# A change to a kernel

A Trainium2 kernel in Tile. Each change is traced through the code before it is run; then its result is given, and at the end why.

## The inputs

From the reference program:

~~~python
D_MODEL = 1024
BATCH = 1
SEQ = 256
DEPTH = 2
DEC_BATCH = 1
DEC_SEQ = 512
PAST_LEN = 128
N_MIXERS = 2
N_A_LAYERS = (DEPTH + 1) // 2
N_B_LAYERS = DEPTH // 2
HEAD_DIM = 64
ROPE_THETA = 10000.0
RMS_EPS = 1e-6
BLOCK = 128
A_HEADS = D_MODEL // HEAD_DIM
A_KV_HEADS = A_HEADS // 4
A_GROUP = A_HEADS // A_KV_HEADS
A_Q_DIM = A_HEADS * HEAD_DIM
A_KV_DIM = A_KV_HEADS * HEAD_DIM
A_IN_DIM = A_Q_DIM + 2 * A_KV_DIM
WINDOW = 128
A_SPAN = BLOCK + 2 * WINDOW
B_HEADS = D_MODEL // (2 * HEAD_DIM)
B_QK_DIM = B_HEADS * 2 * HEAD_DIM
B_V_DIM = B_HEADS * 2 * HEAD_DIM
B_IN_DIM = 2 * B_QK_DIM + B_V_DIM
D_FF = int(math.ceil(8 * D_MODEL / 3 / 256) * 256)
kernel_name = "hybrid_swa_sink_diffattn_encoder"
_drawn_inputs = setup_inputs
def setup_inputs(seed: int = 0) -> dict:
    key = jax.random.key(seed)
    ks = jax.random.split(key, 20)
    f32 = jnp.float32
    def w(k, shape, fan_in):
        return jax.random.normal(k, shape, f32) * (fan_in ** -0.5)
    def gain(k, shape):
        return 1.0 + 0.05 * jax.random.normal(k, shape, f32)
    return {
        "x_prompt": jax.random.normal(ks[0], (BATCH, SEQ, D_MODEL), f32),
        "x_sample": jax.random.normal(ks[1], (DEC_BATCH, DEC_SEQ, D_MODEL), f32),
        "norm_mix_pre": gain(ks[2], (DEPTH, D_MODEL)),
        "norm_mix_post": gain(ks[3], (DEPTH, D_MODEL)),
        "norm_ffn_pre": gain(ks[4], (DEPTH, D_MODEL)),
        "norm_ffn_post": gain(ks[5], (DEPTH, D_MODEL)),
        "a_w_in": w(ks[6], (N_A_LAYERS, D_MODEL, A_IN_DIM), D_MODEL),
        "a_w_o": w(ks[7], (N_A_LAYERS, A_Q_DIM, D_MODEL), A_Q_DIM),
        "a_sinks": jax.random.normal(ks[8], (N_A_LAYERS, A_HEADS), f32),
        "b_w_in": w(ks[9], (N_B_LAYERS, D_MODEL, B_IN_DIM), D_MODEL),
        "b_w_o": w(ks[10], (N_B_LAYERS, B_V_DIM, D_MODEL), B_V_DIM),
        "b_lambda_q1": 0.1 * jax.random.normal(ks[11], (N_B_LAYERS, HEAD_DIM), f32),
        "b_lambda_k1": 0.1 * jax.random.normal(ks[12], (N_B_LAYERS, HEAD_DIM), f32),
        "b_lambda_q2": 0.1 * jax.random.normal(ks[13], (N_B_LAYERS, HEAD_DIM), f32),
        "b_lambda_k2": 0.1 * jax.random.normal(ks[14], (N_B_LAYERS, HEAD_DIM), f32),
        "b_subln": gain(ks[15], (N_B_LAYERS, 2 * HEAD_DIM)),
        "ffn_w_gate_up": w(ks[16], (DEPTH, D_MODEL, 2 * D_FF), D_MODEL),
        "ffn_w_down": w(ks[17], (DEPTH, D_FF, D_MODEL), D_FF),
    }
def setup_inputs(seed=0):
    import zlib
    import numpy as np
    out = dict(_drawn_inputs(seed))
    spreads = {}
    factors = {'a_sinks': 8.0, 'b_lambda_k2': 3.644}
    for name, (base, spread) in spreads.items():
        noise = np.random.default_rng([zlib.crc32(name.encode()), seed]).standard_normal(out[name].shape)
        drawn = base * np.exp(spread * noise) if base else spread * noise
        out[name] = __import__('jax').numpy.asarray(drawn.astype(out[name].dtype))
    for name, factor in factors.items():
        out[name] = (out[name] * factor).astype(out[name].dtype)
    return out
~~~

## The kernel

This version passes the check below. Parts that the changes do not touch are left out, as marked.

~~~python
import math
from contextlib import ExitStack
import concourse.bass as bass
import concourse.tile as tile
from concourse import mybir
from concourse._compat import with_exitstack
from concourse.masks import make_identity
F32 = mybir.dt.float32
F32R = mybir.dt.float32r
BF16 = mybir.dt.bfloat16
AF = mybir.ActivationFunctionType
ALU = mybir.AluOpType
AX = mybir.AxisListType
PSUM = bass.MemoryType.PSUM
P = 128
D = 1024
KT = D // P
HD = 64
# ... lines 19 to 23 left out
NT = 6
HALF = 384
EPS = 1e-6
MASK = -3.0e38
LAMBDA_INIT = 0.8 - 0.6 * math.exp(-0.3)
PHASES = (range(0, 6), range(6, 12), range(12, 18), range(18, 22))
def seq_of(t):
    for first, n in SEQS:
        if first <= t < first + n:
            return first, n
    raise ValueError(t)
# ... lines 35 to 54 left out
):
    nc = tc.nc
    const = ctx.enter_context(tc.tile_pool(name="const", bufs=1))
    dram = ctx.enter_context(tc.tile_pool(name="dram", bufs=1, space=bass.MemoryType.DRAM))
# ... lines 59 to 61 left out
    hpool = ctx.enter_context(tc.tile_pool(name="hpool", bufs=1))
    scr = ctx.enter_context(tc.tile_pool(name="scr", bufs=3))
    small = ctx.enter_context(tc.tile_pool(name="small", bufs=8))
    ps = ctx.enter_context(tc.tile_pool(name="ps", bufs=8, space=PSUM))
    def bank(name):
        return ps.tile([P, 512], F32, tag="ps", name=name)
# ... lines 68 to 74 left out
    for name, step, mult in (("mask_l", 1, -1), ("mask_r", -1, 1)):
# ... lines 76 to 81 left out
        masks.append(m)
    cos_sb = const.tile([P, 4, HD], F32, name="cos_sb")
    sin_sb = const.tile([P, 4, HD], F32, name="sin_sb")
    mhalf = const.tile([P, 8], F32, name="mhalf")
    nc.vector.memset(mhalf, -0.5)
    sink = const.tile([P, 16], F32, name="sink")
    nsink = const.tile([P, 16], F32, name="nsink")
    subl = const.tile([P, 1], F32, name="subl")
    nlam = const.tile([P, 1], F32, name="nlam")
    def small_inputs():
        nc.scalar.dma_start(out=cos_sb, in_=cos)
        nc.scalar.dma_start(out=sin_sb, in_=sin)
        nc.scalar.dma_start(out=sink, in_=sinks.partition_broadcast(P))
        nc.scalar.dma_start(out=subl, in_=subln.rearrange("(p o) -> p o", o=1))
# ... lines 96 to 102 stand in the diff
        nc.vector.tensor_reduce(out=lsum, in_=lprod, axis=AX.X, op=ALU.add)
        lexp = const.tile([P, 2], F32, name="lexp")
        nc.scalar.activation(out=lexp, in_=lsum, func=AF.Exp)
        nc.vector.scalar_tensor_tensor(
            out=nlam, in0=lexp[:, 1:2], scalar=-LAMBDA_INIT, in1=lexp[:, 0:1],
            op0=ALU.add, op1=ALU.subtract,
        )
    slabs = []
    for gi in range(4):
        slabs += [(wa[gi, i], 768) for i in range(4)]
    slabs += [(wo[0, n2, i], 1024) for n2 in range(2) for i in range(4)]
    def ffn_slabs(layer):
# ... lines 115 to 128 left out
    def fetch(upto):
        while state["dma"] < min(upto, len(slabs)):
            i = state["dma"]
            src, n = slabs[i]
# ... lines 133 to 136 left out
    def prepare(upto):
        while state["split"] < min(upto, len(slabs)):
            i = state["split"]
            fetch(i + 1)
            raw, n = raws.pop(i), slabs[i][1]
            hi = wpool.tile([P, 1024], F32R, tag="whi", name=f"whi{i}", bufs=RING)
            lo = wpool.tile([P, 1024], F32R, tag="wlo", name=f"wlo{i}", bufs=RING)
            nc.scalar.copy(out=hi[:, :n], in_=raw[:, :n])
            nc.vector.tensor_tensor(
                out=lo[:, :n], in0=raw[:, :n], in1=hi.bitcast(F32)[:, :n], op=ALU.subtract)
            parts[i] = hi, lo
            state["split"] += 1
            fetch(i + 1 + RAW)
# ... lines 150 to 154 left out
    def free(n_live):
        prepare(state["used"] - n_live + RING)
    def split(hi, lo, src):
        nc.scalar.copy(out=hi, in_=src)
        nc.vector.tensor_tensor(out=lo, in0=src, in1=hi.bitcast(F32), op=ALU.subtract)
# ... lines 160 to 170 left out
    def releasing(steps, n):
        out = []
        for i, s in enumerate(steps):
            out.append(s)
            if (i + 1) % (len(steps) // n) == 0:
                out.append(lambda live=n - 1 - i // (len(steps) // n): free(live))
        return out
    def weave(a, b):
        na, nb = len(a), len(b)
        ia = ib = 0
        while ia < na or ib < nb:
            if ib >= nb or (ia < na and ia * nb <= ib * na):
                a[ia]()
                ia += 1
# ... lines 185 to 205 stand in the diff
        return g
    h_hi = [hpool.tile([P, KT, HALF], F32R, name=f"hhi{i}") for i in range(2)]
    h_lo = [hpool.tile([P, KT, HALF], F32R, name=f"hlo{i}") for i in range(2)]
    def htile(t, k):
        half, at = t // 3, (t % 3) * P
        return h_hi[half][:, k, at:at + P], h_lo[half][:, k, at:at + P]
    x_in = [xp[t * P:(t + 1) * P, :] if t < 2 else xs[(t - 2) * P:(t - 1) * P, :] for t in range(NT)]
    x_out = [yp[t * P:(t + 1) * P, :] if t < 2 else ys[(t - 2) * P:(t - 1) * P, :] for t in range(NT)]
    x_at = [x_in]
    for i in range(3):
        x_at.append([dram.tile([P, D], F32, name=f"xd{i}_{t}") for t in range(NT)])
    x_at.append(x_out)
    def load_x(sub, t):
        x = xpool.tile([P, D], F32, tag="x", name=f"x{sub}_{t}")
        nc.sync.dma_start(out=x, in_=x_at[sub][t])
        return x
    def transposes(src, t, name, scale=None):
        half, at = t // 3, (t % 3) * P
        def step(b):
            tp = bank(f"tp_{name}_{b}")
            for j in range(4):
                k = 4 * b + j
                nc.tensor.transpose(tp[:, j * P:(j + 1) * P], src[:, k * P:(k + 1) * P], ident)
            v = tp.rearrange("p (k n) -> p k n", k=4)
            h4 = h_hi[half][:, 4 * b:4 * b + 4, at:at + P]
            l4 = h_lo[half][:, 4 * b:4 * b + 4, at:at + P]
            if scale is None:
                split(h4, l4, v)
            else:
                nc.scalar.activation(out=h4, in_=v, func=AF.Copy, scale=scale)
                nc.vector.scalar_tensor_tensor(
# ... lines 237 to 249 stand in the diff
        t2 = ap.tile([P, n, HD], F32, tag="rope2", name=f"r2_{name}", bufs=1)
        h = HD // 2
        nc.vector.tensor_tensor(
            out=t1[:, :n], in0=src, in1=cos_sb[:, pos:pos + 1, :].broadcast_to([P, n, HD]), op=ALU.mult)
        nc.vector.tensor_tensor(
            out=t2[:, :n, :h], in0=src[:, :, h:], in1=sin_sb[:, pos:pos + 1, :h].broadcast_to([P, n, h]), op=ALU.mult)
        nc.vector.tensor_tensor(
            out=t2[:, :n, h:], in0=src[:, :, :h], in1=sin_sb[:, pos:pos + 1, h:].broadcast_to([P, n, h]), op=ALU.mult)
        nc.vector.tensor_tensor(out=dst, in0=t1[:, :n], in1=t2[:, :n], op=ALU.add)
    def column_blocks(taken, width):
        return [tuple(w[:, j * width:(j + 1) * width] for w in s) for s in taken for j in range(2)]
    def out_unit(t, wk, o, n2, name):
        pm = bank(name)
        steps = product_steps(pm, [(htile(t, k), wk[k]) for k in range(KT)])
        if t == NT - 1:
            steps = releasing(steps, 4)
        return steps + [lambda: nc.scalar.copy(out=o[t][:, n2 * 512:(n2 + 1) * 512], in_=pm)]
    def mixer_a(gp, g_next, first_steps):
        with ExitStack() as st:
            ap = st.enter_context(tc.tile_pool(name="apool", bufs=1))
            o = [ap.tile([P, D], F32, name=f"oa{t}") for t in range(NT)]
            kh, kl, vv, q, wk = {}, {}, {}, {}, {}
            pending = {}
            def unit(i):
                gi, t = divmod(i, NT)
                first, n = seq_of(t)
                if t == 0:
                    wk[gi] = column_blocks(take(4), HALF)
                    free(4)
                pm = bank(f"pqa_{i}")
                steps = product_steps(pm[:, :HALF], [(htile(t, k), wk[gi][k]) for k in range(KT)])
                if t == NT - 1:
                    steps = releasing(steps, 4)
                def end():
                    if t == first:
                        vv[gi, first] = ap.tile([P, n, HD], F32, tag=f"v{first}", name=f"va{gi}_{first}", bufs=2)
# ... lines 286 to 292 stand in the diff
                        out=sp[:, 0:4, 1], in0=qk[:, 0:4], in1=sp.bitcast(F32)[:, 0:4, 0], op=ALU.subtract)
                    nc.vector.tensor_tensor(
                        out=sp[:, 5], in0=qk[:, 4:5].broadcast_to([P, 2, HD]), in1=sp.bitcast(F32)[:, 4], op=ALU.subtract)
                    def turn():
                        if t == first:
                            kh[gi, first] = ap.tile([P, n * P], F32R, tag=f"kh{first}", name=f"kha{gi}_{first}")
                            kl[gi, first] = ap.tile([P, n * P], F32R, tag=f"kl{first}", name=f"kla{gi}_{first}")
                        q[i] = ap.tile([P, 4, P], F32R, tag="q", name=f"qa{i}", bufs=4)
                        tq, tk = ps.tile([P, 512], F32R, tag="ps", name=f"tqa{i}"), ps.tile([P, 512], F32R, tag="ps", name=f"tka{i}")
                        at = slice((t - first) * P, (t - first + 1) * P)
                        for j in range(2):
                            nc.tensor.transpose(tk[:, j * P:(j + 1) * P], sp[:, 4 + j].rearrange("p a d -> p (a d)"), ident_r)
                        for j in range(4):
# ... lines 306 to 312 stand in the diff
            def score(i, j):
                gi, t = divmod(i, NT)
                first, n = seq_of(t)
# ... lines 316 to 326 stand in the diff
                nc.tensor.matmul(s, q[i][:, j], kl[gi, first][:, keys], start=False, stop=not (left or right))
                if left:
                    nc.tensor.matmul(s[:, :P], ident_b, masks[0], start=False, stop=not right)
                if right:
                    nc.tensor.matmul(s[:, (nk - 1) * P:], ident_b, masks[1], start=False, stop=True)
# ... lines 332 to 384 stand in the diff
                    fill = first_steps.pop(i, []) + unit(i)
                else:
# ... lines 387 to 427 stand in the diff
            o = [ap.tile([P, D], F32, name=f"ob{t}") for t in range(NT)]
            ssh = [ap.tile([P, 8], F32, name=f"ssh{t}") for t in range(NT)]
            kk, vv, q, wk = {}, {}, {}, {}
            pending = {}
            def unit(i):
                h, t = divmod(i, NT)
                first, n = seq_of(t)
                if t == 0:
                    wk[h] = column_blocks(take(4), HALF)
                    free(4)
                pm = bank(f"pqb_{i}")
                steps = product_steps(pm[:, :HALF], [(htile(t, k), wk[h][k]) for k in range(KT)])
                if t == NT - 1:
                    steps = releasing(steps, 4)
                def end():
# ... lines 443 to 451 stand in the diff
                    nc.vector.tensor_tensor(
                        out=sp[:, 0:2, 1], in0=qk[:, 0:2], in1=sp.bitcast(F32)[:, 0:2, 0], op=ALU.subtract)
                    nc.vector.tensor_tensor(
                        out=sp[:, 4:6], in0=k2, in1=sp.bitcast(F32)[:, 2:4], op=ALU.subtract)
                    def turn():
                        if t == first:
                            kk[h, first] = ap.tile([P, 4, n * P], F32R, tag=f"k{first}", name=f"kb{h}_{first}")
                        q[i] = ap.tile([P, 2, P], F32R, tag="q", name=f"qb{i}", bufs=5)
                        tq, tk = ps.tile([P, 512], F32R, tag="ps", name=f"tqb{i}"), ps.tile([P, 512], F32R, tag="ps", name=f"tkb{i}")
                        at = slice((t - first) * P, (t - first + 1) * P)
                        for j in range(4):
                            nc.tensor.transpose(tk[:, j * P:(j + 1) * P], sp[:, 2 + j].rearrange("p a d -> p (a d)"), ident_r)
                        for j in range(2):
                            nc.tensor.transpose(tq[:, j * P:(j + 1) * P], sp[:, j].rearrange("p a d -> p (a d)"), ident_r)
                        nc.scalar.copy(out=kk[h, first][:, :, at], in_=tk.bitcast(F32).rearrange("p (k n) -> p k n", k=4))
                        nc.vector.tensor_copy(out=q[i].rearrange("p h n -> p (h n)"), in_=tq.bitcast(F32)[:, :256])
                    pending[i] = turn
                return steps + [end]
            blocks = {}
            def score(i):
                h, t = divmod(i, NT)
# ... lines 473 to 478 stand in the diff
                    nc.tensor.matmul(s, q[i][:, c], kk[h, first][:, 2 + c], start=False, stop=True)
# ... lines 480 to 486 stand in the diff
                    es.append(e)
                rden = small.tile([P, 2], F32, tag="rden", name=f"rden{i}")
                nc.vector.reciprocal(out=rden, in_=den)
                rho = small.tile([P, 1], F32, tag="rho", name=f"rho{i}")
                nc.vector.scalar_tensor_tensor(
                    out=rho, in0=rden[:, 1:2], scalar=den[:, 0:1], in1=nlam, op0=ALU.mult, op1=ALU.mult)
                a = es[0]
                nc.vector.scalar_tensor_tensor(
                    out=a[:, :n * P], in0=es[1][:, :n * P], scalar=rho, in1=es[0][:, :n * P],
                    op0=ALU.mult, op1=ALU.add)
                blocks[i] = a, rden
            aTs = {}
            def turn_e(i):
                first, n = seq_of(i % NT)
                a, _ = blocks[i]
                tp = bank(f"tpa{i}")
                for c in range(n):
                    nc.tensor.transpose(tp[:, c * P:(c + 1) * P], a[:, c * P:(c + 1) * P], ident)
                aT = ap.tile([P, 512], F32, tag="eT", name=f"aT{i}", bufs=2)
                nc.scalar.copy(out=aT[:, :n * P], in_=tp[:, :n * P])
                aTs[i] = aT
            def values(i):
                h, t = divmod(i, NT)
                first, n = seq_of(t)
                _, rden = blocks.pop(i)
                aT = aTs.pop(i)
                po = bank(f"pob{i}")
                for c in range(n):
                    nc.tensor.matmul(
                        po[:, :P], aT[:, c * P:(c + 1) * P], vv[h, first][:, c],
                        start=(c == 0), stop=(c == n - 1))
                oh = o[t][:, h * P:(h + 1) * P]
# ... lines 519 to 525 stand in the diff
                out = []
                if new is not None:
                    out.append(lambda: score(new))
                if len(order) >= 2 and order[-2] is not None:
                    out.append(lambda i=order[-2]: turn_e(i))
                if len(order) >= 3 and order[-3] is not None:
                    out.append(lambda i=order[-3]: values(i))
                return out
# ... lines 534 to 567 stand in the diff
            fp = st.enter_context(tc.tile_pool(name=f"fpool{layer}", bufs=1))
            y = [fp.tile([P, D], F32, name=f"yf{layer}_{t}") for t in range(NT)]
            act, ws, live = {}, {}, [0]
            def gate_up(c, half):
                if half == 0:
                    act[c] = (fp.tile([P, NT * P], F32R, tag="ahi", name=f"ahi{layer}_{c}", bufs=6),
                              fp.tile([P, NT * P], F32R, tag="alo", name=f"alo{layer}_{c}", bufs=6))
                    ws[c] = take(2)
                    live[0] += 2
                    free(live[0])
                a_hi, a_lo = act[c]
                cols = slice(half * HALF, (half + 1) * HALF)
                outs = []
                for w, nm in zip(ws[c], "gu"):
                    pm = bank(f"p{nm}{layer}_{c}_{half}")
                    products(pm[:, :HALF], [
                        (tuple(v[:, k * P:(k + 1) * P] for v in w),
                         (h_hi[half][:, k, :], h_lo[half][:, k, :])) for k in range(KT)])
                    outs.append(pm[:, :HALF])
                    if half == 1:
                        live[0] -= 1
                        free(live[0])
                sg = fp.tile([P, HALF], F32, tag="sg", name=f"sg{layer}_{c}_{half}", bufs=2)
                nc.scalar.activation(out=sg, in_=outs[0], func=AF.Silu)
# ... lines 592 to 598 stand in the diff
                    c0, c1 = chunks[:2]
                    run = [(c0, 0), (c1, 0), (c0, 1), (c1, 1)] + [(c, h) for c in chunks[2:] for h in range(2)]
                else:
                    run = [(c, h) for c in chunks for h in range(2)]
                for n, (c, h) in enumerate(run):
                    for s in first_steps.pop(n, []):
                        s()
                    gate_up(c, h)
                last = pi == len(PHASES) - 1
                def down(t, n2, wk):
                    cols = slice(n2 * 512, (n2 + 1) * 512)
                    pm = bank(f"pd{layer}_{pi}_{n2}_{t}")
                    products(pm, [
                        (tuple(v[:, t * P:(t + 1) * P] for v in act[c]), wk[i]) for i, c in enumerate(chunks)])
                    if pi == 0:
                        nc.scalar.copy(out=y[t][:, cols], in_=pm)
                    else:
                        nc.vector.tensor_tensor(out=y[t][:, cols], in0=pm, in1=y[t][:, cols], op=ALU.add)
                n_w = len(chunks) // 2
                if not last:
                    for n2 in range(2):
                        wk = column_blocks(take(n_w), 512)
                        free(n_w)
                        for t in range(NT):
                            down(t, n2, wk)
                        free(0)
# ... lines 625 to 666 stand in the diff
    c = np.ascontiguousarray
    out = {}
    out["xp"] = c(f("x_prompt").reshape(256, D))
    out["xs"] = c(f("x_sample").reshape(512, D))
    out["g_pre"] = c(np.stack([f("norm_mix_pre")[0], f("norm_ffn_pre")[0], f("norm_mix_pre")[1], f("norm_ffn_pre")[1]]))
    out["g_post"] = c(np.stack([f("norm_mix_post")[0], f("norm_ffn_post")[0], f("norm_mix_post")[1], f("norm_ffn_post")[1]]))
    def groups(w, n):
        return c(w.reshape(4, 2, P, n, HALF).transpose(3, 0, 2, 1, 4).reshape(n, 4, P, 2 * HALF))
    w = f("a_w_in")[0]
    q, k, v = w[:, :1024].reshape(D, 4, 256), w[:, 1024:1280].reshape(D, 4, 64), w[:, 1280:].reshape(D, 4, 64)
    out["wa"] = groups(np.concatenate([q, k, v], axis=2), 4)
    w = f("b_w_in")[0]
    q, k, v = (w[:, i * 1024:(i + 1) * 1024].reshape(D, 8, 128) for i in range(3))
    out["wb"] = groups(np.concatenate([q, k, v], axis=2), 8)
    def halves(w):
        nk = w.shape[0] // 256
# ... lines 683 to 716 left out
~~~

## The check

Each version is built for the chip and then run in the instruction-level simulator with its race detector on. The run must end, and the outputs must be finite and agree with the reference within bounds. A version can fail by a data race, a semaphore race, a deadlock, NaN or inf, wrong values, a read of memory that it has not written, or a refusal by the build. The simulator fills memory that was never written with NaN and refuses most reads of bytes that still belong to an earlier tile. Tile gives a tile its slot at its first write; tiles of one tag take their slots in the order in which the code first writes them, while other ready work may be reordered; a deadlock over slots is found when the kernel is built.

## Change 1, to the kernel above

~~~diff
--- before.py
+++ after.py
@@ -96,7 +96,7 @@
         lam_in = const.tile([P, 4, HD], F32, name="lam_in")
         nc.scalar.dma_start(out=lam_in, in_=lams.partition_broadcast(P))
         nc.vector.tensor_scalar(out=nsink, in0=sink, scalar1=-1.0, scalar2=None, op0=ALU.mult)
-        nc.vector.tensor_scalar(out=subl, in0=subl, scalar1=1.0 - LAMBDA_INIT, scalar2=None, op0=ALU.mult)
+        nc.vector.tensor_scalar(out=subl, in0=subl, scalar1=(1.0 - LAMBDA_INIT) * P ** 0.5, scalar2=None, op0=ALU.mult)
         lprod = const.tile([P, 2, HD], F32, name="lprod")
         nc.vector.tensor_tensor(out=lprod, in0=lam_in[:, 0:2, :], in1=lam_in[:, 2:4, :], op=ALU.mult)
         lsum = const.tile([P, 2], F32, name="lsum")
@@ -185,21 +185,20 @@
             else:
                 b[ib]()
                 ib += 1
-    def rstd(ss, n, name):
+    def rstd(ss, eps, name):
         w = ss.shape[1]
-        v = small.tile([P, 8], F32, tag="var", name=f"var_{name}")
-        nc.vector.tensor_scalar(out=v[:, :w], in0=ss, scalar1=1.0 / n, scalar2=EPS, op0=ALU.mult, op1=ALU.add)
         r = small.tile([P, 8], F32, tag="rstd", name=f"rstd_{name}")
-        nc.gpsimd.tensor_tensor(out=r[:, :w], in0=v[:, :w], in1=mhalf[:, :w], op=ALU.pow)
+        nc.gpsimd.scalar_tensor_tensor(
+            out=r[:, :w], in0=ss, scalar=eps, in1=mhalf[:, :w], op0=ALU.add, op1=ALU.pow)
         return r[:, :w]
-    def normed(src, g, name, y=None):
-        if y is None:
-            y = scr.tile([P, D], F32, tag="y", name=f"y_{name}")
+    def row_rstd(src, junk, name):
         ss = small.tile([P, 1], F32, tag="ss", name=f"ss_{name}")
-        nc.scalar.activation(out=y, in_=src, func=AF.Square, accum_out=ss)
-        r = rstd(ss, D, name)
+        nc.scalar.activation(out=junk, in_=src, func=AF.Square, scale=D ** -0.5, accum_out=ss)
+        return rstd(ss, EPS, name)
+    def scaled(y, src, r, g):
         nc.vector.scalar_tensor_tensor(out=y, in0=src, scalar=r, in1=g, op0=ALU.mult, op1=ALU.mult)
-        return y
+    def new_y(name):
+        return scr.tile([P, D], F32, tag="y", name=f"y_{name}")
     def gain(src, tag, name):
         g = gpool.tile([P, D], F32, tag=tag, name=f"{tag}{name}")
         nc.scalar.dma_start(out=g, in_=src.partition_broadcast(P))
@@ -237,13 +236,40 @@
                     out=l4, in0=v, scalar=scale, in1=h4.bitcast(F32), op0=ALU.mult, op1=ALU.subtract)
         return [lambda: step(0), lambda: step(1)]
     def finish(sub, t, m, x, gp, g):
-        y = normed(m, gp, f"post{sub}_{t}")
-        nc.vector.tensor_tensor(out=x, in0=x, in1=y, op=ALU.add)
-        nc.sync.dma_start(out=x_at[sub + 1][t], in_=x)
+        y = new_y(f"{sub}_{t}")
+        r = {}
+        def stage_a():
+            r[0] = row_rstd(m, y, f"post{sub}_{t}")
+        def stage_b():
+            scaled(y, m, r[0], gp)
+            nc.vector.tensor_tensor(out=x, in0=x, in1=y, op=ALU.add)
+            nc.sync.dma_start(out=x_at[sub + 1][t], in_=x)
+            if g is not None:
+                r[1] = row_rstd(x, y, f"pre{sub + 1}_{t}")
+        def stage_c():
+            scaled(y, x, r[1], g)
+        def stage_d():
+            for s in transposes(y, t, f"h{sub + 1}_{t}"):
+                s()
+        return [stage_a, stage_b] + ([stage_c, stage_d] if g is not None else [])
+    def staged(sub, units, m, gp, g):
+        st = {}
+        for t in range(NT):
+            x = load_x(sub, t)
+            units[t][0]()
+            if t >= 2 and g is not None:
+                st[t - 2][2]()
+            if t >= 1:
+                st[t - 1][1]()
+            units[t][1]()
+            if t >= 2 and g is not None:
+                st[t - 2][3]()
+            st[t] = finish(sub, t, m[t], x, gp, g)
+            st[t][0]()
         if g is None:
+            st[NT - 1][1]()
             return []
-        y = normed(x, g, f"pre{sub + 1}_{t}", y)
-        return transposes(y, t, f"h{sub + 1}_{t}")
+        return [st[NT - 2][2], st[NT - 1][1], st[NT - 2][3], st[NT - 1][2], st[NT - 1][3]]
     def rope(ap, dst, src, n, t, name):
         pos = t - seq_of(t)[0]
         t1 = ap.tile([P, n, HD], F32, tag="rope1", name=f"r1_{name}", bufs=1)
@@ -286,7 +312,7 @@
                     nc.scalar.copy(out=vv[gi, first][:, t - first], in_=pm[:, 320:384])
                     qk = ap.tile([P, 5, HD], F32, tag="qk", name=f"qk{i}", bufs=2)
                     rope(ap, qk, pm[:, :320].rearrange("p (n d) -> p n d", d=HD), 5, t, f"a{i}")
-                    sp = ap.tile([P, 6, 2, HD], F32R, tag="sp", name=f"sp{i}", bufs=1)
+                    sp = ap.tile([P, 6, 2, HD], F32R, tag="sp", name=f"sp{i}", bufs=2)
                     nc.scalar.copy(out=sp[:, 0:4, 0], in_=qk[:, 0:4])
                     nc.scalar.copy(out=sp[:, 4], in_=qk[:, 4:5].broadcast_to([P, 2, HD]))
                     nc.vector.tensor_tensor(
@@ -306,7 +332,7 @@
                             nc.tensor.transpose(tq[:, j * P:(j + 1) * P], sp[:, j].rearrange("p a d -> p (a d)"), ident_r)
                         nc.scalar.copy(out=kh[gi, first][:, at], in_=tk.bitcast(F32)[:, 0:P])
                         nc.scalar.copy(out=kl[gi, first][:, at], in_=tk.bitcast(F32)[:, P:2 * P])
-                        nc.vector.tensor_copy(out=q[i].rearrange("p h n -> p (h n)"), in_=tq.bitcast(F32))
+                        nc.scalar.copy(out=q[i].rearrange("p h n -> p (h n)"), in_=tq.bitcast(F32))
                     pending[i] = turn
                 return steps + [end]
             blocks = {}
@@ -316,11 +342,6 @@
                 k0, k1 = max(first, t - 1), min(first + n, t + 2)
                 nk = k1 - k0
                 keys = slice((k0 - first) * P, (k1 - first) * P)
-                if j == 0:
-                    negm = small.tile([P, 4], F32, tag="negm", name=f"negm{i}")
-                    den = small.tile([P, 4], F32, tag="den", name=f"den{i}")
-                    blocks[i] = negm, den, []
-                negm, den, es = blocks[i]
                 s = bank(f"sc{i}_{j}")[:, :nk * P]
                 left, right = k0 < t, k1 > t + 1
                 nc.tensor.matmul(s, q[i][:, j], kh[gi, first][:, keys], start=True, stop=False)
@@ -332,53 +353,62 @@
                 mx = small.tile([P, 1], F32, tag="mx", name=f"mx{i}_{j}")
                 nc.vector.tensor_reduce(out=mx, in_=s, axis=AX.X, op=ALU.max)
                 h = gi * 4 + j
+                negm = small.tile([P, 1], F32, tag="negm", name=f"negm{i}_{j}")
                 nc.vector.tensor_scalar(
-                    out=negm[:, j:j + 1], in0=mx, scalar1=-HD ** -0.5, scalar2=nsink[:, h:h + 1],
-                    op0=ALU.mult, op1=ALU.min)
-                e = ap.tile([P, 384], F32, tag="e", name=f"e{i}_{j}", bufs=4)
+                    out=negm, in0=mx, scalar1=-HD ** -0.5, scalar2=nsink[:, h:h + 1], op0=ALU.mult, op1=ALU.min)
+                if j % 2 == 0:
+                    e2[0] = new_y(f"e{i}_{j}")
+                e = e2[0][:, j % 2 * 512:j % 2 * 512 + nk * P]
+                den = small.tile([P, 2], F32, tag="den", name=f"den{i}_{j}")
                 nc.scalar.activation(
-                    out=e[:, :nk * P], in_=s, func=AF.Exp, bias=negm[:, j:j + 1], scale=HD ** -0.5,
-                    accum_out=den[:, j:j + 1])
-                es.append(e)
+                    out=e, in_=s, func=AF.Exp, bias=negm, scale=HD ** -0.5, accum_out=den[:, 0:1])
+                nc.scalar.activation(out=den[:, 1:2], in_=negm, func=AF.Exp, bias=sink[:, h:h + 1])
+                blocks[i, j] = e, den
+            e2 = {}
+            def normalize(i, j):
+                e, den = blocks[i, j]
+                nc.vector.tensor_tensor(out=den[:, 0:1], in0=den[:, 0:1], in1=den[:, 1:2], op=ALU.add)
+                nc.vector.reciprocal(out=den[:, 0:1], in_=den[:, 0:1])
+                nc.vector.tensor_scalar(out=e, in0=e, scalar1=den[:, 0:1], scalar2=None, op0=ALU.mult)
             eTs = {}
             def turn_e(i, j):
-                t = i % NT
-                first, n = seq_of(t)
-                nk = min(first + n, t + 2) - max(first, t - 1)
-                e = blocks[i][2][j]
+                e, _ = blocks.pop((i, j))
+                nk = e.shape[1] // P
                 tp = bank(f"tpe{i}_{j}")
                 for c in range(nk):
                     nc.tensor.transpose(tp[:, c * P:(c + 1) * P], e[:, c * P:(c + 1) * P], ident)
-                eT = ap.tile([P, 384], F32, tag="eT", name=f"eT{i}_{j}", bufs=3)
-                nc.scalar.copy(out=eT[:, :nk * P], in_=tp[:, :nk * P])
-                eTs[i, j] = eT
-            pos = {}
-            def values(i, j):
+                if j == 0:
+                    eTs[i] = ap.tile([P, 3, 2, 2, P], F32, tag="eT", name=f"eT{i}", bufs=2)
+                nc.scalar.copy(
+                    out=eTs[i][:, :nk, j % 2, j // 2], in_=tp[:, :nk * P].rearrange("p (c n) -> p c n", c=nk))
+            def values(i):
                 gi, t = divmod(i, NT)
                 first, n = seq_of(t)
                 k0, k1 = max(first, t - 1), min(first + n, t + 2)
-                if j == 0:
-                    pos[i] = bank(f"poa{i}")
-                po, eT = pos[i], eTs.pop((i, j))
+                po, eT = bank(f"poa{i}"), eTs.pop(i)
                 for c in range(k1 - k0):
-                    nc.tensor.matmul(
-                        po[:, j * HD:(j + 1) * HD], eT[:, c * P:(c + 1) * P], vv[gi, first][:, k0 + c - first],
-                        start=(c == 0), stop=(c == k1 - k0 - 1))
-                if j < 3:
-                    return
-                negm, den, _ = blocks.pop(i)
-                es = small.tile([P, 4], F32, tag="es", name=f"es{i}")
-                nc.vector.tensor_tensor(out=es, in0=negm, in1=sink[:, gi * 4:gi * 4 + 4], op=ALU.add)
-                nc.scalar.activation(out=es, in_=es, func=AF.Exp)
-                nc.vector.tensor_tensor(out=den, in0=den, in1=es, op=ALU.add)
-                nc.vector.reciprocal(out=den, in_=den)
-                nc.vector.tensor_tensor(
-                    out=o[t][:, gi * 256:(gi + 1) * 256].rearrange("p (h d) -> p h d", d=HD),
-                    in0=po[:, :256].rearrange("p (h d) -> p h d", d=HD),
-                    in1=den[:, :].rearrange("p (h o) -> p h o", o=1).broadcast_to([P, 4, HD]), op=ALU.mult)
-            LAG = 3
+                    for r in range(2):
+                        nc.tensor.matmul(
+                            po[r * HD:(r + 1) * HD, :256], vv[gi, first][:, k0 + c - first],
+                            eT[:, c, r].rearrange("p h n -> p (h n)"), start=(c == 0), stop=(c == k1 - k0 - 1))
+                nc.scalar.copy(out=o[t][:, gi * 256:(gi + 1) * 256], in_=po[:, :256])
+            def split_o(t):
+                half, at = t // 3, (t % 3) * P
+                split(h_hi[half][:, :, at:at + P], h_lo[half][:, :, at:at + P],
+                      o[t].rearrange("p (k n) -> p k n", k=KT))
+            LAG = 4
             n_units = 4 * NT
             items = [(i, j) for i in range(n_units) for j in range(4)]
+            n_items = len(items)
+            def item(n):
+                if n < n_items:
+                    score(*items[n])
+                if 1 <= n <= n_items:
+                    normalize(*items[n - 1])
+                if 2 <= n <= n_items + 1:
+                    turn_e(*items[n - 2])
+                if n >= 6 and n % 4 == 2:
+                    values(n // 4 - 1)
             wk_o = []
             for i in range(n_units + LAG):
                 if i < n_units:
@@ -387,41 +417,39 @@
                     t = i - n_units
                     if t == 0:
                         wk_o = column_blocks(take(4), 512)
-                    fill = transposes(o[t], t, f"o0_{t}") + out_unit(t, wk_o, o, 0, f"po0_0_{t}")
-                if i - 1 in pending:
-                    fill = fill[:5] + [pending.pop(i - 1)] + fill[5:]
+                        split_o(0)
+                    fill = out_unit(t, wk_o, o, 0, f"po0_0_{t}")
+                    fill = fill[:5] + [lambda t=t: split_o(t + 1)] + fill[5:]
+                if i - 2 in pending:
+                    fill = fill[:4] + [pending.pop(i - 2)] + fill[4:]
                 att = []
                 if i >= LAG:
                     for j in range(4):
                         n = (i - LAG) * 4 + j
-                        att.append(lambda n=n: score(*items[n]))
-                        if n >= 1:
-                            att.append(lambda n=n: turn_e(*items[n - 1]))
-                        if n >= 2:
-                            att.append(lambda n=n: values(*items[n - 2]))
+                        att.append(lambda n=n: item(n))
                 weave(att, fill)
-            n = len(items)
-            turn_e(*items[n - 1])
-            values(*items[n - 2])
-            values(*items[n - 1])
-            return project(o, 0, 0, None, gp, g_next, wk_o, LAG)
-    def project(o, layer, sub, scale, gp, g_next, wk, done):
+            for n in range(n_items, n_items + 3):
+                item(n)
+            return project(o, 0, 0, lambda t: [lambda: split_o(t)], gp, g_next, wk_o, LAG)
+    def project(o, layer, sub, turn_o, gp, g_next, wk, done):
         for t in range(done, NT):
-            for s in transposes(o[t], t, f"o{layer}_{t}", scale):
-                s()
+            if t + 1 < NT:
+                for s in turn_o(t + 1):
+                    s()
             for s in out_unit(t, wk, o, 0, f"po{layer}_0_{t}"):
                 s()
         wk = column_blocks(take(4), 512)
-        later = {}
+        units = {}
         for t in range(NT):
-            x = load_x(sub, t)
-            for s in out_unit(t, wk, o, 1, f"po{layer}_1_{t}"):
-                s()
-            later[t] = finish(sub, t, o[t], x, gp, g_next)
-            if t >= 2:
-                for s in later.pop(t - 2):
+            steps = []
+            def half(i, t=t, steps=steps):
+                if i == 0:
+                    steps += out_unit(t, wk, o, 1, f"po{layer}_1_{t}")
+                n = len(steps) // 2
+                for s in (steps[:n] if i == 0 else steps[n:]):
                     s()
-        return later
+            units[t] = [lambda half=half: half(0), lambda half=half: half(1)]
+        return staged(sub, units, o, gp, g_next)
     def mixer_b(gp, g_next, first_steps):
         with ExitStack() as st:
             ap = st.enter_context(tc.tile_pool(name="bpool", bufs=1))
@@ -443,9 +471,9 @@
                     if t == first:
                         vv[h, first] = ap.tile([P, n, P], F32, tag=f"v{first}", name=f"vb{h}_{first}", bufs=2)
                     nc.scalar.copy(out=vv[h, first][:, t - first], in_=pm[:, 256:384])
-                    qk = ap.tile([P, 4, HD], F32, tag="qk", name=f"bqk{i}", bufs=1)
+                    qk = ap.tile([P, 4, HD], F32, tag="qk", name=f"bqk{i}", bufs=2)
                     rope(ap, qk, pm[:, :256].rearrange("p (n d) -> p n d", d=HD), 4, t, f"b{i}")
-                    sp = ap.tile([P, 6, 2, HD], F32R, tag="sp", name=f"bsp{i}", bufs=1)
+                    sp = ap.tile([P, 6, 2, HD], F32R, tag="sp", name=f"bsp{i}", bufs=2)
                     k2 = qk[:, 2:4].rearrange("p c (o d) -> p c o d", o=1).broadcast_to([P, 2, 2, HD])
                     nc.scalar.copy(out=sp[:, 0:2, 0], in_=qk[:, 0:2])
                     nc.scalar.copy(out=sp[:, 2:4], in_=k2)
@@ -473,6 +501,7 @@
                 first, n = seq_of(t)
                 den = small.tile([P, 2], F32, tag="den", name=f"bden{i}")
                 es = []
+                e2 = scr.tile([P, D], F32, tag="y", name=f"be{i}")
                 for c in range(2):
                     s = bank(f"bsc{i}_{c}")[:, :n * P]
                     nc.tensor.matmul(s, q[i][:, c], kk[h, first][:, c], start=True, stop=False)
@@ -480,7 +509,7 @@
                     mx = small.tile([P, 1], F32, tag="mx", name=f"bmx{i}_{c}")
                     nc.vector.tensor_reduce(out=mx, in_=s, axis=AX.X, op=ALU.max)
                     nc.vector.tensor_scalar(out=mx, in0=mx, scalar1=-HD ** -0.5, scalar2=None, op0=ALU.mult)
-                    e = ap.tile([P, 512], F32, tag="e", name=f"be{i}_{c}", bufs=3)
+                    e = e2[:, c * 512:c * 512 + 512]
                     nc.scalar.activation(
                         out=e[:, :n * P], in_=s, func=AF.Exp, bias=mx, scale=HD ** -0.5,
                         accum_out=den[:, c:c + 1])
@@ -519,7 +548,13 @@
                 nc.scalar.activation(out=oh, in_=po[:, :P], func=AF.Copy, scale=rden[:, 0:1])
                 sq = ap.tile([P, P], F32, tag="sq", name=f"sq{i}")
                 nc.scalar.activation(out=sq, in_=oh, func=AF.Square, accum_out=ssh[t][:, h:h + 1])
-            plan = {1: (2 - NT, 3 - NT), 2: (4 - NT, 5 - NT), 3: (None,), 4: (0,), 5: (1,)}
+            def sub_norm(t):
+                r = rstd(ssh[t], P * EPS, f"sub{t}")
+                ov = o[t].rearrange("p (h d) -> p h d", d=P)
+                nc.vector.tensor_tensor(
+                    out=ov, in0=ov, in1=r.rearrange("p (h o) -> p h o", o=1).broadcast_to([P, 8, P]), op=ALU.mult)
+            plan = {0: (None, None), 2: (2 - NT, 3 - NT), 3: (4 - NT, 5 - NT), 4: (0,), 5: (1,)}
+            last_plan = {0: (None, None), 2: (2 - NT, 3 - NT), 3: (4 - NT, 5 - NT), 4: (0, 1), 5: (None, None)}
             order = []
             def advance(new):
                 order.append(new)
@@ -534,34 +569,35 @@
             for i in range(8 * NT):
                 h, t = divmod(i, NT)
                 fill = first_steps.pop(i, []) + unit(i)
-                if i - 1 in pending:
-                    fill = fill[:5] + [pending.pop(i - 1)] + fill[5:]
+                if i - 2 in pending:
+                    fill = fill[:4] + [pending.pop(i - 2)] + fill[4:]
                 att = []
-                for b in plan.get(t, ()):
+                plan_h = plan if h < 7 else last_plan
+                for b in plan_h.get(t, ()):
                     if b is None or h * NT + b >= 0:
                         att += advance(None if b is None else h * NT + b)
                 weave(att, fill)
-            def sub_norm(t):
-                r = rstd(ssh[t], P, f"sub{t}")
-                ov = o[t].rearrange("p (h d) -> p h d", d=P)
-                nc.vector.tensor_tensor(
-                    out=ov, in0=ov, in1=r.rearrange("p (h o) -> p h o", o=1).broadcast_to([P, 8, P]), op=ALU.mult)
-            pending.pop(8 * NT - 1)()
+            sub_norm(0)
+            sub_norm(1)
             wk_o = column_blocks(take(4), 512)
-            for s in advance(7 * NT + 2):
+            pending.pop(8 * NT - 2)()
+            turn_o = [transposes(o[t], t, f"o1_{t}", subl) for t in range(4)]
+            out = [out_unit(t, wk_o, o, 0, f"po1_0_{t}") for t in range(3)]
+            for s in turn_o[0] + out[0][:4] + [pending.pop(8 * NT - 1)] + out[0][4:] + turn_o[1]:
                 s()
             att = []
-            for b in range(7 * NT + 3, 8 * NT):
+            for b in range(7 * NT + 2, 8 * NT):
                 att += advance(b)
-            att += advance(None) + advance(None)
-            fill = []
-            for t in range(2):
-                fill += [lambda t=t: sub_norm(t)] + transposes(o[t], t, f"o1_{t}", subl)
-                fill += out_unit(t, wk_o, o, 0, f"po1_0_{t}")
-            weave(att, fill)
-            for t in range(2, NT):
+            weave(att, out[1])
+            sub_norm(2)
+            weave(advance(None), turn_o[2])
+            sub_norm(3)
+            weave(advance(None), out[2][:4])
+            for s in turn_o[3] + out[2][4:]:
+                s()
+            for t in range(4, NT):
                 sub_norm(t)
-            return project(o, 1, 2, subl, gp, g_next, wk_o, 2)
+            return project(o, 1, 2, lambda t: transposes(o[t], t, f"o1_{t}", subl), gp, g_next, wk_o, 3)
     def ffn(layer, gp, g_next, first_steps):
         sub = 2 * layer + 1
         with ExitStack() as st:
@@ -592,7 +628,6 @@
                 nc.vector.tensor_tensor(out=sg, in0=outs[1], in1=sg, op=ALU.mult)
                 nc.scalar.copy(out=a_hi[:, cols], in_=sg)
                 nc.vector.tensor_tensor(out=a_lo[:, cols], in0=sg, in1=a_hi.bitcast(F32)[:, cols], op=ALU.subtract)
-            later = {}
             for pi, chunks in enumerate(PHASES):
                 chunks = list(chunks)
                 if pi == 0:
@@ -625,42 +660,41 @@
                 else:
                     wks = [column_blocks(take(n_w), 512) for _ in range(2)]
                     free(2 * n_w)
-                    for t in range(NT):
-                        x = load_x(sub, t)
-                        for n2 in range(2):
-                            down(t, n2, wks[n2])
+                    def half(t, n2):
+                        down(t, n2, wks[n2])
                         if t == NT - 1:
-                            free(0)
-                        later[t] = finish(sub, t, y[t], x, gp, g_next)
-                        if t >= 2:
-                            for s in later.pop(t - 2):
-                                s()
+                            free(n_w if n2 == 0 else 0)
+                    units = {t: [lambda t=t: half(t, 0), lambda t=t: half(t, 1)] for t in range(NT)}
+                    later = staged(sub, units, y, gp, g_next)
         return later
     xs_sb = [load_x(0, t) for t in range(3)]
     g_in = gain(g_pre[0], "gpre", "0")
     fetch(RAW)
-    small_inputs()
     y_in = {}
     def enter(t):
         x = xs_sb[t] if t < 3 else load_x(0, t)
-        y_in[t] = normed(x, g_in, f"pre0_{t}")
+        y_in[t] = new_y(f"pre0_{t}")
+        scaled(y_in[t], x, row_rstd(x, y_in[t], f"pre0_{t}"), g_in)
     def entered(t):
         for s in transposes(y_in.pop(t), t, f"h0_{t}"):
             s()
         if t + 3 < NT:
             enter(t + 3)
-    for t in range(3):
-        enter(t)
+    enter(0)
+    prepare(2)
+    enter(1)
+    prepare(4)
+    enter(2)
     ready = {t: [lambda t=t: entered(t)] for t in range(NT)}
-    prepare(4)
+    small_inputs()
     gp, g = gain(g_post[0], "gpost", "0"), gain(g_pre[1], "gpre", "1")
     later = mixer_a(gp, g, ready)
     gp, g = gain(g_post[1], "gpost", "1"), gain(g_pre[2], "gpre", "2")
-    later = ffn(0, gp, g, {1: later[4], 2: later[5]})
+    later = ffn(0, gp, g, {0: later[:2], 1: later[2:4], 2: later[4:]})
     gp, g = gain(g_post[2], "gpost", "2"), gain(g_pre[3], "gpre", "3")
-    later = mixer_b(gp, g, {1: later[4], 3: later[5]})
+    later = mixer_b(gp, g, {0: later[:2], 1: later[3:4], 2: later[2:3], 3: later[4:]})
     gp = gain(g_post[3], "gpost", "3")
-    ffn(1, gp, None, {1: later[4], 2: later[5]})
+    ffn(1, gp, None, {0: later[:2], 1: later[2:4], 2: later[4:]})
 def _layout(inp):
     import numpy as np
     f = lambda n: np.asarray(inp[n])
~~~

### Trace

1. Hunks in order.
   - `subl` is now scaled by `(1.0 - LAMBDA_INIT) * P ** 0.5`.
   - `rstd` drops the `var` tag and uses one GpSimd instruction. `normed` becomes `row_rstd`, `scaled` and `new_y`.
   - `finish` returns stages, and `staged` pipelines them.
   - Mixer A: `sp` has 2 slots, and the q copy moves to ScalarE. `negm` and `den` are kept per item. `e` lives in tag `y`. `eT` is [P,3,2,2,P] with 2 slots. `values` now gives a transposed product, `split_o` replaces the PE transposes, and LAG is 4.
   - `project` takes `turn_o` and runs each unit in two halves.
   - Mixer B: `qk` and `sp` have 2 slots, `e2` is in tag `y`, and there are new plans and a new tail.
   - FFN: the last phase goes through `staged`. Top level: loads are reordered and the `later` maps are new.

2. Norm arithmetic. `Square` with `scale=D ** -0.5` accumulates sum(x²)/D, and adding EPS then raising to -0.5 gives the old value. For `sub_norm`, `(sum + P*EPS)^-0.5` is the old rstd divided by sqrt(P), and `subl` carries sqrt(P), so the product is equal. `mhalf` is [P,8], and the widths used are 1 and 8.

3. Is the new GpSimd instruction legal? Its operands `ss`, `mhalf` and `r` are all SBUF, so the ban on PSUM does not apply. The op `pow` already ran there as `tensor_tensor`. The Trainium skill does not say whether this engine takes `scalar_tensor_tensor`, so this remains a residual risk.

4. `staged`, trip t=0: x0, unit 0, a(0). Trip t=2: x2, first half, c(0), b(1), second half, d(0), a(2). Trip t=5: c(3), b(4), d(3), a(5). The return value is [c4, b5, d4, c5, d5]. Tag `y` holds t-1 and t after d(t-2), so its 3 slots suffice. x(t) may have to wait for c(t-3), which does not need x(t), so no cycle forms.

5. Consumers. The FFN runs c4,b5 before n=0, d4,c5 before n=1 and d5 before n=2. The first half-1 unit is n=2, `(c0, 1)`, so h tiles 3 to 5 are ready. Mixer B runs `later[3:4]` = c5 at 1, `later[2:3]` = d4 at 2 and d5 at 3. c5 follows b5, and units 4 and 5 come after both.

6. Does b5 read something already gone? `scaled(y, m, r[0], gp)` reads `m` = `o[5]` (or `y[5]`), whose pool's `with` block has closed. It also reads the old `gp` after the next gain was traced. Key 0 puts b5 ahead of the first `gate_up` or `unit`, hence ahead of any write into the next pool. Nothing b5 needs comes from that pool. The old gain case resembles `g_in`, read by `enter(3)` after `g_pre[1]` is loaded. Slots are freed after all accessors, so a later traced read still holds them. Whether the builder refuses an access after a pool closes is not in the printed lines. This stays open as the main risk.

7. Mixer A schedule. Unit i's turn runs in trip i+2 and its scores in trip i+4. Score t needs key t+1, turned in trip t+3. `kh[gi,2]` is first written in trip 6gi+4, and its predecessor is last read in trip 6gi+3. For `kh[gi,0]` the trips are 6gi+2 and 6gi-1. q has at most 3 live of 4. `sp[i]` is read at fill position 4 of trip i+2, before that trip's `end`, so 2 slots suffice.

8. Items. Item n scores n, normalizes n-1 and transposes n-2. For unit u the last transpose is at 4u+5 and `values(u)` at 4u+6. There `turn_e` of unit u+1 has just opened a second `eT`, so 2 are live. Pair tiles in `y`: item 4 opens one while items 2 and 3 hold another, and y_in[5] is the third. y_in[4] was freed by `entered(4)`. Three slots fit. The end loop runs 96, 97 and 98, and 98 gives `values(23)`.

9. Layout of `values`. lhsT is V [128 keys, 64] and rhs is `eT[:, c, r]` as [128, 256]. The output is partitions r*64.. by 256 columns. Head j sits at r=j%2 and column block j//2, so feature (j//2)*128+(j%2)*64+d falls in k-tile 2gi+j//2 at partition r*64+d. `split_o` reads `p (k n)` with k=8, which matches. Do the two open groups in one bank clash? They occupy partitions 0-63 and 64-127. The Trainium skill's PSUM page says `first_mm` clears only the bank times the quadrants written, so neither group erases the other.

10. Sink: negm = min(-scale*max, -sink). The second `Exp` gives exp(negm+sink), and adding it before the reciprocal gives the old denominator. Normalizing e before the product is equivalent.

11. Is `split_o(t+1)` traced before its data? In trip 24 `values(19)` (t=1) is att[2] (n=82), and `split_o(1)` is fill index 6. att[2] goes first when 2*nb <= 4*6, so nb <= 12. `product_steps` is left out. With one step per k, nb = 8+1+1+1 = 11 and 22 <= 24 holds. In trips 26 and 27 nb = 10, the index is 5, and 20 <= 20 also lets att[2] go first. With 24 single-matmul steps o[1]'s last 256 columns would be unwritten. Its length is not shown; the eight pairs passed and the exact fit point to 8. `split_o(0)` follows `values(18)` from trip 23, and `split_o(5)` follows item 98.

12. Mixer B. At t=2 the q tiles are previous 2 to 5 plus the new 0, which is 5 of 5. `kk[h,2]` is written at t=4 after its old reads at t=3. For h=7, t=4 scores 0 and 1, and t=5's two Nones finish both values, so `sub_norm(0)` and `sub_norm(1)` see full `ssh`. Blocks 44 to 47 then give values 44 and 45 before `sub_norm(2)` and `sub_norm(3)`. The two Nones give 46 and 47 before 4 and 5. `turn_o[t]` always precedes the copy into `o[t]`.

13. Space. apool goes from 60,928 to 65,536 B (+3,072 sp, -6,144 e, +7,680 eT). bpool was 65,216 B and becomes 63,168 B. fpool is 64,512 B. The peak pool grows by 320 B, while dropping `var` and `es` frees 8*32*2 = 512 B. The net is down.

14. Weights. At t=5 the halves call `free(n_w)` and then `free(0)`, with `wks[1]` still live between them. `half` extends its list only for i=0, so the releases run once.

15. Weighing: no certain fault is found. The riskiest access is b5's read of `o[5]` after its pool closed. It is ordered ahead of new writes by `{0: later[:2], ...}` and covered by releases that depend on every accessor. Next come the length of `product_steps` and the GpSimd form. The forecast is a pass.

Verdict before the run: it passes the check (chance of passing: 66 in 100).

### Result

The version was refused by the build.

~~~text
ValueError: I-146: Engine Pool is invalid for TensorScalarPtr instruction. Must be DVE. A scalar_tensor_tensor runs only on the Vector engine (DVE), and the compiler refuses the program. Use nc.vector.scalar_tensor_tensor
  line 683, in trunk: enter(0)
  line 677, in enter: scaled(y_in[t], x, row_rstd(x, y_in[t], f"pre0_{t}"), g_in)
  line 197, in row_rstd: return rstd(ss, EPS, name)
  line 191, in rstd: nc.gpsimd.scalar_tensor_tensor(
~~~

## Trying a fix

Step 3 left this form open as a residual risk. In `rstd` the line `nc.gpsimd.scalar_tensor_tensor(` puts a fused add and `pow` on Pool, and the message allows that instruction only on DVE. The first call, `enter(0)`, meets it. The printed kernel uses `pow` only in a GpSimd `tensor_tensor`, so that form should return.

~~~diff
--- before.py
+++ after.py
@@ -189,6 +189,6 @@
         w = ss.shape[1]
         r = small.tile([P, 8], F32, tag="rstd", name=f"rstd_{name}")
-        nc.gpsimd.scalar_tensor_tensor(
-            out=r[:, :w], in0=ss, scalar=eps, in1=mhalf[:, :w], op0=ALU.add, op1=ALU.pow)
+        nc.vector.tensor_scalar(out=r[:, :w], in0=ss, scalar1=eps, scalar2=None, op0=ALU.add)
+        nc.gpsimd.tensor_tensor(out=r[:, :w], in0=r[:, :w], in1=mhalf[:, :w], op=ALU.pow)
         return r[:, :w]
     def row_rstd(src, junk, name):
~~~

VectorE adds `eps` into `r` and GpSimd raises `r` in place, both in forms that the passing kernel already used. No tile or tag is added, so the `small` pool keeps its size, and Tile orders the two engines. The arithmetic of the change stays. The refusal came at the first `enter`, so later faults may have been hidden: the read of `o[5]` after its pool closes, the old gains, and the order of `split_o(1)`. Chance of passing: 66 in 100.

The patched version passed the check.

The run confirms that the two-instruction form builds and that the rest of the change passes with it; the patched version was not run on a chip. The patch cures the fault for the check. It gives up the single GpSimd instruction: the `eps` add is back on VectorE, so GpSimd's `pow` waits for VectorE, as before the change. None of the later faults that the forecast feared showed.

## Why change 1 failed

The message itself states the deciding rule: a `scalar_tensor_tensor` runs only on the Vector engine. It names no condition on operands, shapes or schedule. Every later norm would meet the same line. Before the change `rstd` kept to two accepted forms, `nc.vector.tensor_scalar` for the scale and EPS, then `nc.gpsimd.tensor_tensor` with `ALU.pow`.

On a chip. The build refuses this version, so no program exists and nothing reaches a chip.

The trace in hindsight. Step 3 visited the right line but did not follow it through. It noted that `ss`, `mhalf` and `r` are in SBUF and that `pow` "already ran there as `tensor_tensor`", then left the engine question as "a residual risk". The earlier `tensor_tensor` shows that the op `pow` is accepted on GpSimd. It says nothing about another instruction kind on that engine.

The printed code gave a warning: every `scalar_tensor_tensor` in the printed lines of the kernel before the change is on `nc.vector`, and the diff introduces the only `nc.gpsimd` one. That is a pattern and not a proof, but it deserved the top rank. Step 15 instead ranked b5's read of `o[5]` after its pool closed first and put "the GpSimd form" last. The patched version keeps that read, and the traced order of `split_o(1)` from step 11, and it passed.

Step 13 counts the dropped tags correctly. The old `var` tag held 8 slots of [P, 8] F32, and `es` held 8 slots of [P, 4], each padded to 32 bytes, so dropping them frees 8*32 + 8*32 = 512 B. The narrower `negm` and `den` still take 32 bytes a slot and free nothing.

To carry over. When a change moves work to another engine or fuses it there, check that the instruction kind is allowed on that engine, apart from its ALU op and operand memory: `pow` accepted in a `tensor_tensor` on GpSimd does not make a `scalar_tensor_tensor` legal there.
